# A change to a kernel

A Trainium2 kernel in raw Bass. Each change is traced through the code before it is run; then its result is given, and at the end why.

## The inputs

From the reference program:

~~~python
D_MODEL = 1024
BATCH = 1
SEQ = 512
DEPTH = 2
HEAD_DIM = 64
N_TOK_HEADS = 12
N_KV_HEADS = 3
GQA_GROUP = N_TOK_HEADS // N_KV_HEADS
N_MEM_HEADS = 4
N_MEM = 256
Q_W = N_TOK_HEADS * HEAD_DIM
KV_W = N_KV_HEADS * HEAD_DIM
QM_W = N_MEM_HEADS * HEAD_DIM
IN_W = Q_W + 2 * KV_W + QM_W
MIX_WIDTH = Q_W + QM_W
D_FF = -(-8 * D_MODEL // (3 * 256)) * 256
N_MIXERS = 3
BLOCK = 128
A_RADIUS = 128
C_GROUPS = ((128, 1), (512, 4), (2048, 16))
ROPE_THETA = 500000.0
ROPE_DIMS = HEAD_DIM // 4
AXIAL_THETA = 10000.0
GRID_W = 64
EPS = 1e-6
N_A = (DEPTH + 2) // N_MIXERS
N_B = (DEPTH + 1) // N_MIXERS
ATTN_SCALE = HEAD_DIM ** -0.5
DEPTH_2 = 1
RW_HEADS = 8
RW_HEAD_DIM = 64
RW_DIM = RW_HEADS * RW_HEAD_DIM
W_LORA = 64
A_LORA = 64
G_LORA = 128
GN_EPS = 64e-5
MLA_HEADS = 8
QK_NOPE = 64
QK_ROPE = 32
V_HEAD = 64
Q_LORA = 384
KV_LORA = 256
ROPE_THETA_2 = 10000.0
Q_BLOCK = 128
N_GROUPS = 4
EXPERTS_PER_GROUP = 8
N_EXPERTS = N_GROUPS * EXPERTS_PER_GROUP
TOP_K = 2
D_EXPERT = 256
def setup_inputs(seed=0):
    out = dict(first_inputs(seed))
    for name, value in second_inputs(seed + 1).items():
        if name != "x":
            out[name + "_2"] = value
    return out
def setup_inputs(seed=0):
    import zlib
    import numpy as np
    out = dict(_drawn_inputs(seed))
    spreads = {}
    factors = {'mem_norm_g': 2.865,
     'attn_sink': 8.0,
     'qk_norm_g': 7.762,
     'g_ffn_post': 2.87,
     'mix_norm_g_2': 5.446,
     'rw_w_up_2': 27.824,
     'rw_a0_2': 5.454,
     'rw_k_k_2': 24.824,
     'rw_k_a_2': 3.383,
     'rw_gn_w_2': 46.59,
     'rw_gn_b_2': 55.077,
     'mla_g_qa_2': 8.0,
     'mla_g_kva_2': 7.623,
     'ffn_norm_g_2': 14.521,
     'moe_b_group_2': 38.606,
     'moe_b_router_2': 44.701,
     'final_norm_g_2': 7.788}
    for name, (base, spread) in spreads.items():
        noise = np.random.default_rng([zlib.crc32(name.encode()), seed]).standard_normal(out[name].shape)
        drawn = base * np.exp(spread * noise) if base else spread * noise
        out[name] = __import__('jax').numpy.asarray(drawn.astype(out[name].dtype))
    for name, factor in factors.items():
        out[name] = (out[name] * factor).astype(out[name].dtype)
    return out
~~~

## The kernel

This version passes the check below. Parts that the changes do not touch are left out, as marked.

~~~python
from contextlib import ExitStack, nullcontext
import numpy as np
import concourse.bass as bass
from concourse import mybir
F32 = mybir.dt.float32
I32 = mybir.dt.int32
F32R = mybir.dt.float32r
U32 = mybir.dt.uint32
ALU = mybir.AluOpType
ACT = mybir.ActivationFunctionType
AX = mybir.AxisListType.X
P = 128
NT = 4
# ... lines 14 to 21 left out
CONST = {}
# ... lines 23 to 50 left out
    up = lambda n: (s // (2 * n) == t // (2 * n)) & (s % (2 * n) < n) & (t % (2 * n) >= n)
# ... lines 52 to 86 left out
    last = None
# ... lines 88 to 91 left out
    def up(self, *name):
        self.n += self.step
        self.at[name] = self.n
        self.by.last = (self.sem, self.n)
        return self.sem, self.step
# ... lines 97 to 99 left out
def build(nc, I, out, hn_scr, y_scr, x_scr, consts):
    with ExitStack() as ctx:
# ... lines 102 to 105 left out
        pe, vec, act, pool, queue = [Order() for _ in range(5)]
# ... lines 107 to 110 left out
        def place(name, col, n, dt=F32):
            assert 0 <= col and col + n <= AR_N, (name, col, n)
            if dt == F32:
                return arena[:, col:col + n]
            return nc.alloc_sbuf_tensor_at(name, [P, n], dt, offset=arena_at + 4 * col)[:, :]
# ... lines 116 to 121 left out
        X = i4(Xf)
# ... lines 123 to 126 left out
        C = place("C", top, NCONST)
        k_ = lambda n: C[:, CONST[n][0]:CONST[n][1]]
        ident = k_("ident")
# ... lines 130 to 137 left out
        st = place("st", st0, 900)
# ... lines 139 to 164 left out
        seat, freed = {}, [None] * 8
# ... lines 166 to 168 left out
        allb, mainb, sideb = Turn(range(8)), Turn(range(6)), Turn((6, 7))
        def bank(e, key, by, step, of=allb):
            b = of.ids[of.n % len(of.ids)]
            of.n += 1
            if freed[b] is not None:
                e.wait_ge(*freed[b][0][freed[b][1]])
            freed[b] = (by, step)
            seat[key if isinstance(key, tuple) else (key,)] = b
            return ps[b]
        held = lambda *key: ps[seat.get(key, 0) if Mark.counting else seat[key]]
        def mm(e, o, l, r, start, stop):
            return e.matmul(o, l, r, start=start, stop=stop, skip_group_check=True)
# ... lines 181 to 228 left out
        ZJ, MISCJ, CQJ, CKJ, QUJ, KVJ = (46, 47, 49, 50), 48, 51, 52, 53, 54
# ... lines 230 to 235 left out
        slot_done = {}
# ... lines 237 to 253 left out
        NORMS = dict(
# ... lines 255 to 258 left out
        NS = {tag: (small(4), small(4)) for tag in NORMS}
        p_norm, v_norm = mark("norm_turned", pe), mark("norm_step", vec)
        a_norm, g_pow = mark("norm_squared", act), mark("root_taken", pool)
        def a_norm_tile(e, tag, i):
            src, nt, D_, scr, g, dst = NORMS[tag]
# ... lines 264 to 268 left out
        def v_norm_tile(e, tag, i):
            src, nt, D_, scr, g, dst = NORMS[tag]
            ms, rs = [a[:, i:i + 1] for a in NS[tag]]
            e.wait_ge(*a_norm[tag, i])
            e.tensor_scalar(ms, ms, eps6, None, ALU.add).then_inc(*v_norm.up(tag, "ms", i))
# ... lines 274 to 281 left out
        def p_norm_tile(e, tag, i):
            src, nt, D_, scr, g, dst = NORMS[tag]
# ... lines 284 to 369 left out
        TM = place("TM", U0 + 9728, 1024)
# ... lines 371 to 429 left out
        def v_head_norm(e, i):
            H = QKV[:, i, 0:960].rearrange("p (h d) -> p h d", d=64)
            sq = PBf[:, 0:960].rearrange("p (h d) -> p h d", d=64)
            ms, rs = TM[:, 0:15], TM[:, 16:31]
# ... lines 434 to 456 left out
        def a_head_root(e, i):
            ms = TM[:, 0:15]
# ... lines 459 to 490 left out
        def p_scores(e, u):
            for h in range(4):
                by = (v_att, ("max", u["name"], h)) if u["mask"] is not None else (a_att, ("exp", u["name"], h))
                bk = bank(e, ("s", u["name"], h), *by)
                pairs = u["qk"](h)
# ... lines 496 to 637 left out
        def p_attention(e, l, names):
            us = [unit(*n) for n in names]
# ... lines 640 to 658 left out
        def v_attention(e, l, names, olds=None):
            us = [unit(*n) for n in names]
# ... lines 661 to 675 left out
        def a_attention(e, l, names):
            us = [unit(*n) for n in names]
# ... lines 678 to 720 left out
            e.tensor_tensor(HT[:, 4 * q:4 * q + 4, i * P:(i + 1) * P], k4(held(tag, "T", i, q)),
                            g[:, 4 * q:4 * q + 4].unsqueeze(2).broadcast_to((P, 4, P)), ALU.mult).then_inc(
                *v_post.up(*tag, "out", i, q))
# ... lines 724 to 807 left out
        def p_gate_up(e, l):
            hh = (k3(T16r), k3(HTr))
# ... lines 810 to 829 left out
                    e.scalar_tensor_tensor(TMPG[q], TMPG[q], 1.0, held("gu", l, c, q, 0), ALU.add, ALU.mult).then_inc(
                        *v_gu.up("t1", l, c, q))
                    e.wait_ge(*p_gu[l, c, q, 1])
                    e.wait_ge(*vec.last)
                    e.scalar_tensor_tensor(FT(2 * c + q), TMPG[q], 0.5, held("gu", l, c, q, 1), ALU.mult, ALU.mult).then_inc(
                        *v_gu.up("t2", l, c, q))
# ... lines 836 to 918 left out
        ZH, ZL = both("ZH", U0 + 7168, 4096), both("ZL", U0 + 11264, 4096)
        Z = k3(at("Z", 0, 7168))
# ... lines 921 to 923 left out
        def p_columns(e):
            first = p_rows(e, 0)
            hh = (k3(ZH[1]), k3(ZL[1]))
# ... lines 927 to 945 left out
        def v_columns(e):
# ... lines 947 to 961 left out
            for s4, (c0, nc_) in enumerate(ZC):
# ... lines 963 to 974 left out
                if s4 == 0:
                    e.wait_ge(*a_z["tanh", 13])
                    e.tensor_scalar(Z[:, 13, :], Z[:, 13, :], 0.5, 0.5, ALU.mult, ALU.add).then_inc(*v_z.up("g"))
            for _ in first:
                pass
        def a_columns(e):
            first = a_rows(e, 0)
            for q in range(4):
                c = slice(1024 * q, 1024 * q + 1024)
                e.wait_ge(*v_half["zh", q])
                e.activation(ZH[1][:, c], ZH[0][:, c], ACT.Copy).then_inc(*a_half.up("zh", q))
            seen = 0
            for s4, (c0, nc_) in enumerate(ZC):
                for q in range(nc_):
# ... lines 989 to 997 left out
                    e.activation(ZI[:, c % 2, 1:513], held("z", c), ACT.Copy).then_inc(*a_z.up("zi", c))
# ... lines 999 to 1001 left out
                if s4 == 0:
                    e.wait_ge(*v_z["z", 13])
                    e.activation(Z[0:64, 12, :], Z[0:64, 12, :], ACT.Tanh).then_inc(*a_z.up("tanh", 12))
                    e.activation(Z[:, 13, :], Z[:, 13, :], ACT.Tanh, scale=0.5).then_inc(*a_z.up("tanh", 13))
            for _ in first:
                pass
        zorder = [c0 + q for c0, nc_ in ZC for q in range(nc_)]
        before_c = {c: [d for d in zorder[:x] if d % 2 == c % 2][-1] for x, c in enumerate(zorder) if x >= 2}
        p_rw, v_rw, a_rw, g_rw = [mark(n, o) for n, o in (
            ("rw_bank", pe), ("rw_step", vec), ("rw_moved", act), ("rw_mask", pool))]
        v4 = lambda ap: ap.rearrange("p (m n) -> p m n", m=4)
        i8 = lambda ap: ap.rearrange("p (i n) -> p i n", i=8)
        by_half = lambda ap, cc: ap.rearrange("p (m c n) -> p m c n", c=2, n=64)[:, :, cc, :]
        SETS = []
        for q, base_ in enumerate((place("SET0", 0, 2560), at("SET1", 7168, 2560))):
            SETS.append((v4(base_[:, 0:1024]), base_[:, 1024:1536], base_[:, 1536:2048], base_[:, 2048:2560], small(8)))
        y_, yc, q_ = [place(n, 2560 + 512 * q, 512) for q, n in enumerate(("yv", "yc", "yq"))]
        o_ = [9728]
# ... lines 1020 to 1029 stand in the diff
        LEVELS = (2, 4, 8, 16, 32)
        misc = slot(MISCJ)
        wu, au, gu = misc[0:64, 0:512], misc[64:128, 0:512], misc[:, 512:1024]
# ... lines 1033 to 1038 stand in the diff
            loaded(e, MISCJ)
            e.wait_ge(*v_z["g"])
            bk = bank(e, ("w", j), a_rw, ("w", j), sideb)
            mm(e, bk, wu[:, cs], Z[0:64, 12, :], True, True).then_inc(*p_rw.up("w", j))
            bk = bank(e, ("a", j), a_rw, ("a", j), sideb)
            mm(e, bk, au[:, cs], Z[64:128, 12, :], True, True).then_inc(*p_rw.up("a", j))
# ... lines 1045 to 1049 left out
            bk = bank(e, ("kk", j), v_rw, ("kkmax", j), sideb)
            mm(e, bk, k_("bones"), D_[3], True, True).then_inc(*p_rw.up("kk", j))
            for _ in range(8):
                yield
            e.wait_ge(*v_rw["rk", j])
            bk = bank(e, ("bon", j), v_rw, ("ready", j), sideb)
            mm(e, bk, k_("bones"), T1, True, True).then_inc(*p_rw.up("bon", j))
            yield
        def a_rows(e, j):
            js, BON = slice(j, j + 1), SETS[j % 2][3]
# ... lines 1060 to 1062 left out
            e.activation(T0, held("w", j), ACT.Tanh, bias=w0h[:, js], scale=0.5).then_inc(*a_rw.up("w", j))
            e.wait_ge(*p_rw["a", j])
            e.activation(T4, held("a", j), ACT.Tanh, bias=a0h[:, js], scale=0.5).then_inc(*a_rw.up("a", j))
            yield
            yield
            e.wait_ge(*v_rw["scan", j])
            e.activation(T2, T1, ACT.Exp).then_inc(*a_rw.up("up", j))
            e.activation(T3, T1, ACT.Exp, scale=-1.0).then_inc(*a_rw.up("down", j))
            e.wait_ge(*v_rw["shift", j])
            e.activation(T0, T0, ACT.Exp).then_inc(*a_rw.up("e0", j))
# ... lines 1073 to 1076 left out
            e.activation(BON, BON, ACT.Sqrt).then_inc(*a_rw.up("kk", j))
            for _ in range(8):
                yield
        def v_rows(e, j):
            ARt, KH, BH, BON, Wc = SETS[j % 2]
            r_, k0_, v_ = Z[:, j, :], Z[:, 4 + j, :], Z[:, 8 + j, :]
            js = slice(j, j + 1)
            yield
            e.wait_ge(*a_rw["w", j])
            e.tensor_scalar(T0, T0, C1, C1, ALU.mult, ALU.add).then_inc(*v_rw.up("w", j))
            e.wait_ge(*vec.last)
            e.tensor_tensor_scan(T1, k_("keep"), T0, 0.0, ALU.mult, ALU.add).then_inc(*v_rw.up("scan", j))
# ... lines 1089 to 1092 left out
            e.wait_ge(*a_rw["a", j])
# ... lines 1094 to 1096 left out
            e.tensor_tensor(BON, T5, T5, ALU.mult).then_inc(*v_rw.up("kk2", j))
# ... lines 1098 to 1100 left out
            e.tensor_scalar(BON, held("kk", j), 1e-24, None, ALU.max).then_inc(*v_rw.up("kkmax", j))
            yield
            yield
            e.wait_ge(*a_rw["kk", j])
            e.reciprocal(BON, BON).then_inc(*v_rw.up("kkr", j))
            yield
            e.wait_ge(*vec.last)
            e.tensor_tensor(T5, T5, BON, ALU.mult).then_inc(*v_rw.up("kkn", j))
            e.wait_ge(*a_rw["e0", j])
            e.wait_ge(*vec.last)
            e.scalar_tensor_tensor(ARt[:, :, 0:128], v4(T0), -1.0, v4(T5), ALU.mult, ALU.mult).then_inc(*v_rw.up("at", j))
            yield
            e.tensor_tensor(ARt[:, :, 128:256], v4(T2), v4(r_), ALU.mult).then_inc(*v_rw.up("rt", j))
# ... lines 1114 to 1121 left out
            e.tensor_tensor(KH, T0, T3, ALU.mult).then_inc(*v_rw.up("kh", j))
            e.tensor_tensor(BH, T5, T3, ALU.mult).then_inc(*v_rw.up("bh", j))
            yield
            e.tensor_copy(Wc, T2.rearrange("p (c n) -> p c n", n=64)[:, :, 63]).then_inc(*v_rw.up("wc", j))
            e.scalar_tensor_tensor(T1, r_, gcol("rw_r_k_2")[:, js], T0, ALU.mult, ALU.mult).then_inc(*v_rw.up("rk", j))
# ... lines 1127 to 1134 stand in the diff
            yield
            e.wait_ge(*v_rw["sq", j])
            bk = bank(e, ("var", j), v_rw, ("var", j), sideb)
# ... lines 1138 to 1145 stand in the diff
            yield
            e.wait_ge(*v_rw["var", j])
            e.activation(q_, q_, ACT.Sqrt).then_inc(*a_rw.up("dev", j))
            for _ in range(4):
                yield
        def v_group_norm(e, j):
            BON, js = SETS[j % 2][3], slice(j, j + 1)
            yield
            e.wait_ge(*p_rw["mean", j])
            e.tensor_tensor(yc, y_, held("mean", j), ALU.subtract).then_inc(*v_rw.up("yc", j))
            e.wait_ge(*vec.last)
            e.tensor_tensor(q_, yc, yc, ALU.mult).then_inc(*v_rw.up("sq", j))
            yield
            e.wait_ge(*p_rw["var", j])
            e.tensor_scalar(q_, held("var", j), 64e-5, None, ALU.add).then_inc(*v_rw.up("var", j))
            yield
            yield
            e.wait_ge(*a_rw["dev", j])
            e.reciprocal(q_, q_).then_inc(*v_rw.up("rdev", j))
            yield
            e.wait_ge(*vec.last)
            e.tensor_tensor(yc, yc, q_, ALU.mult).then_inc(*v_rw.up("yn", j))
            e.wait_ge(*vec.last)
            e.tensor_scalar(yc, yc, gcol("rw_gn_w_2")[:, js], gcol("rw_gn_b_2")[:, js], ALU.mult, ALU.add).then_inc(
                *v_rw.up("yw", j))
            yield
            e.wait_ge(*vec.last)
            e.tensor_tensor(yc, yc, BON, ALU.add).then_inc(*v_rw.up("yb", j))
# ... lines 1174 to 1197 stand in the diff
                for m in range(4):
                    t = tr(e, bk[:, m * P:(m + 1) * P], src(m))
                t.then_inc(*p_rw.up("T", j, x))
            yield
            bk = bank(e, ("us", j), a_rw, ("us", j), mainb)
            e.wait_ge(*v_rw["gm", j, 7])
            e.wait_ge(*a_rw["T", j, 0])
            for it in range(8):
# ... lines 1206 to 1211 stand in the diff
                for q in range(2):
                    bk = bank(e, ("t1", j, lv, q), a_rw, ("t1", j, lv, q), mainb)
                    e.wait_ge(*(v_rw["x", j, lv - 1, 2 * q + 1] if lv else v_rw["x0", j, q]))
                    for r in range(4):
# ... lines 1216 to 1222 stand in the diff
                    for r in range(2):
                        it = 2 * q + r
                        if n < 32:
# ... lines 1226 to 1269 stand in the diff
                    t = mm(e, bk[hs, 0:64], Fm[hs, c * 64:c * 64 + 64], Sst[hs, c * 64:c * 64 + 64], True, True)
                t.then_inc(*p_rw.up("st", j, c))
# ... lines 1272 to 1289 stand in the diff
                    e.wait_ge(*v_rw["gm", j, 7])
                if lv >= 2:
                    e.wait_ge(*p_rw["t1", j, lv - 2, 1])
                elif j:
# ... lines 1294 to 1389 stand in the diff
        QS = at("QS", 8832, 3072).rearrange("p (i h d) -> p i h d", i=4, h=8)
        QTh, KTh = [at(n, c, 2048).rearrange("p (h t) -> p h t", h=4) for n, c in (("QTh", 11904), ("KTh", 13952))]
        VV = at("VV", 22016, 2048).rearrange("p (i h d) -> p i h d", i=4, h=8)
        TMP = at("TMP", 26112, 512)
        GX = both("GX", 0, 4096)
        YR = Z[:, 0:4, :]
        posf = small(4)
# ... lines 1397 to 1403 stand in the diff
                for i in range(NT):
                    bk = bank(e, (name, i), even(i), (name, i))
# ... lines 1406 to 1411 stand in the diff
                    p_norm_tile(e, tag, i)
            loaded(e, QUJ)
            w = slot_w(768, 0, 3)(slot(QUJ))
            e.wait_ge(*v_norm["qd", "out", 3, 0])
            for i in range(NT):
                for h in range(2):
                    bk = bank(e, ("qu", i, h), even(h), ("qu", i, h))
                    for k in range(3):
                        t = mm(e, bk[:, 0:384], QDT[:, k, i * P:(i + 1) * P], w[:, k, 384 * h:384 * h + 384], k == 0, k == 2)
                    t.then_inc(*p_la.up("qu", i, h))
            slot_done[QUJ] = (p_la, ("qu", 3, 1))
            loaded(e, KVJ)
            w = slot_w(1024, 0, 2)(slot(KVJ))
            e.wait_ge(*v_norm["kd", "out", 3, 0])
            for i in range(NT):
                for h in range(2):
                    bk = bank(e, ("kv", i, h), a_la, ("v", i, h))
                    for k in range(2):
                        t = mm(e, bk, KDT[:, k, i * P:(i + 1) * P], w[:, k, 512 * h:512 * h + 512], k == 0, k == 1)
                    t.then_inc(*p_la.up("kv", i, h))
            slot_done[KVJ] = (p_la, ("kv", 3, 1))
            for g in range(2):
                for s, src in ((0, QS), (1, KF)):
                    for h in range(4):
                        bk = bank(e, ("hT", g, s, h), even(h), ("hT", g, s, h))
                        e.wait_ge(*v_la["kf"])
                        for i in range(4):
                            t = tr(e, bk[0:96, i * P:(i + 1) * P], src[:, i, 4 * g + h, :])
                        t.then_inc(*p_la.up("hT", g, s, h))
# ... lines 1441 to 1454 stand in the diff
                    if tag == "kd":
                        e.wait_ge(*p_norm["qd", i, 0])
                    a_norm_tile(e, tag, i)
            for i in range(NT):
                e.wait_ge(*p_la["qu", i, 0])
                e.activation(QS[:, i, 0:4, :], held("qu", i, 0)[:, 0:384].rearrange("p (h d) -> p h d", h=4),
                             ACT.Copy).then_inc(*a_la.up("qu", i, 0))
            for i in range(NT):
                for h in range(2):
                    e.wait_ge(*p_la["kv", i, h])
                    b4 = held("kv", i, h).rearrange("p (h d) -> p h d", h=4)
                    e.activation(KF[:, i, 4 * h:4 * h + 4, 0:64], b4[:, :, 0:64], ACT.Copy).then_inc(*a_la.up("k", i, h))
                    e.activation(VV[:, i, 4 * h:4 * h + 4, :], b4[:, :, 64:128], ACT.Copy).then_inc(*a_la.up("v", i, h))
            for q in range(4):
                a_split(e, GX, chunk(1024 * q), "gx", q)
            for g in range(2):
                for s, dst in ((0, QTh), (1, KTh)):
                    for h in (0, 2):
                        e.wait_ge(*p_la["hT", g, s, h])
# ... lines 1474 to 1480 stand in the diff
                return v_la.up(name)
            e.wait_ge(*d_small["all"])
            e.wait_ge(*a_rw["e0", 3])
# ... lines 1484 to 1486 left out
            e.tensor_tensor(a3(ang), posf.unsqueeze(2).broadcast_to((P, 4, 16)), k_("invf").unsqueeze(1).broadcast_to((P, 4, 16)),
# ... lines 1488 to 1506 left out
            e.tensor_tensor(nn, nn, ang, ALU.max).then_inc(*mk)
# ... lines 1508 to 1516 stand in the diff
            for i in range(NT):
                e.wait_ge(*p_la["qu", i, 1])
                e.tensor_copy(QS[:, i, 4:8, :], held("qu", i, 1)[:, 0:384].rearrange("p (h d) -> p h d", h=4)).then_inc(
                    *v_la.up("qu", i, 1))
            e.wait_ge(*p_la["ck", 3])
# ... lines 1522 to 1524 left out
            cb = lambda ap, h: a3(ap).unsqueeze(2).broadcast_to((P, 4, h, 16))
            qv = lambda ap: ap.rearrange("p (i h c) -> p i h c", i=4, h=8)
            e.wait_ge(*a_la["v", 3, 1])
            v_rotate(e, v_la, QS[:, :, :, 64:80], QS[:, :, :, 80:96], QS[:, :, :, 64:80], QS[:, :, :, 80:96],
                     cb(cosm, 8), cb(sinm, 8), qv(HL[1][:, 0:512]), qv(HL[0][:, 0:512]), "rope", "q")
            v_rotate(e, v_la, CK[:, :, 256:272], CK[:, :, 272:288], CK[:, :, 256:272], CK[:, :, 272:288],
                     a3(cosm), a3(sinm), a3(TMP[:, 320:384]), a3(TMP[:, 384:448]), "rope", "k")
            e.wait_ge(*vec.last)
            e.tensor_copy(KF[:, :, :, 64:96], CK[:, :, 256:288].unsqueeze(2).broadcast_to((P, 4, 8, 32))).then_inc(*v_la.up("kf"))
            for g in range(2):
                for s, dst in ((0, QTh), (1, KTh)):
                    for h in (1, 3):
                        e.wait_ge(*p_la["hT", g, s, h])
                        e.tensor_copy(dst[0:96, h, :], held("hT", g, s, h)[0:96, :]).then_inc(*v_la.up("hT", g, s, h))
# ... lines 1539 to 1545 left out
        def p_branches(e):
            hh = (k3(GX[1]), k3(HTr))
            e.wait_ge(*v_rw["yr", 3])
# ... lines 1549 to 1611 left out
        def v_hn_turn(e, i):
            fng = gcol("ffn_norm_g_2")
            for q in range(2):
                e.wait_ge(*p_ou["hn", i, q])
                e.tensor_tensor(HT[:, 4 * q:4 * q + 4, i * P:(i + 1) * P], k4(held("hn", i, q)),
                                fng[:, 4 * q:4 * q + 4].unsqueeze(2).broadcast_to((P, 4, P)), ALU.mult).then_inc(
# ... lines 1618 to 1638 left out
        def v_out_stage(e):
# ... lines 1640 to 1642 left out
            for h in range(2):
                if h == 0:
                    v_take(e, OUTJ(1), 4096)
                for i in range(NT):
                    xs = X[:, i, 512 * h:512 * h + 512]
                    e.wait_ge(*p_ou["ou", h, i])
                    e.tensor_tensor(xs, xs, held("ou", h, i), ALU.add).then_inc(*v_ou.up("x", h, i))
# ... lines 1650 to 1762 left out
        def v_router(e):
# ... lines 1764 to 1771 left out
            two = lambda ap: ap.unsqueeze(1).broadcast_to((P, 2, 4, 32))
# ... lines 1773 to 1959 left out
        def a_expert_down(e, n):
            e.wait_ge(*p_mo["aT", n])
            e.activation(AT_[n % 2], held("aT", n)[:, 0:256].rearrange("p (k t) -> p k t", k=2), ACT.Copy).then_inc(
# ... lines 1963 to 1966 left out
            e.activation(YB[n % 2][:, 0:512], held("y", n, 0), ACT.Copy).then_inc(*a_mo.up("y", n, 0))
# ... lines 1968 to 2001 left out
                    e.sem_inc(m.sem, m.at.get(("last",), 0) - m.at["first",])
# ... lines 2003 to 2088 left out
        def tensor(e):
# ... lines 2090 to 2094 left out
            for l in range(2):
# ... lines 2096 to 2103 left out
                p_attention(e, l, order_of(l))
                p_wo(e, l)
# ... lines 2106 to 2114 stand in the diff
            experts(e, (p_mo,), x=p_expert_x, up=p_expert_up, down=p_expert_down)
        def vector(e):
# ... lines 2117 to 2120 left out
            for l in range(2):
# ... lines 2122 to 2138 left out
                v_attention(e, l, order_of(l))
                v_wo(e, l)
# ... lines 2141 to 2148 stand in the diff
            experts(e, (v_mo,), x=v_expert_x, up=v_expert_up, down=v_expert_down)
            v_final(e)
        def scalar(e):
# ... lines 2152 to 2154 left out
            for l in range(2):
# ... lines 2156 to 2171 left out
                a_attention(e, l, order_of(l))
                a_wo(e, l)
# ... lines 2174 to 2181 stand in the diff
            experts(e, (a_mo, *d_y), up=a_expert_up, down=a_expert_down)
            a_final(e)
        def gpsimd(e):
            e.memset(nhalf, -0.5).then_inc(*g_pow.up("half"))
            e.wait_ge(*g_pow["half"])
            def norm(tag):
                for i in range(NORMS[tag][1]):
                    g_root(e, NS[tag][0][:, i:i + 1], NS[tag][1][:, i:i + 1], v_norm[tag, "ms", i], tag, i)
# ... lines 2190 to 2251 left out
~~~

## The check

Each version is built for the chip and then run in the instruction-level simulator with its race detector on. The run must end, and the outputs must be finite and agree with the reference within bounds. A version can fail by a data race, a semaphore race, a deadlock, NaN or inf, wrong values, a read of memory that it has not written, or a refusal by the build. The simulator fills memory that was never written with NaN and refuses most reads of bytes that still belong to an earlier tile.

## Change 1, to the kernel above

~~~diff
--- before.py
+++ after.py
@@ -1020,10 +1020,12 @@
         def buf(name, n):
             o_[0] += n
             return at(name, o_[0] - n, n)
-        Vt, Kt, Bt, At = [v4(buf(n, 512)) for n in ("Vt", "Kt", "Bt", "At")]
-        GM, XX = i8(buf("GM", 4096)), i8(buf("XX", 2048))
+        Vt0, Kt, Bt = [v4(buf(n, 512)) for n in ("Vt", "Kt", "Bt")]
+        VT = [Vt0, v4(place("Vt1", 9216, 512))]
+        GMS = [i8(buf("GM0", 4096)), i8(place("GM1", 16384, 4096))]
+        XX, AU = i8(buf("XX", 2048)), i8(buf("AU", 1024))
         LM = [i8(buf(f"LM{x}", 1024)) for x in range(2)]
-        T1b, PP, Us, Q2 = i8(buf("T1b", 1024)), i8(buf("PP", 1024)), i8(buf("Us", 512)), v4(buf("Q2", 512))
+        T1b, PP, Q2 = i8(buf("T1b", 1024)), i8(buf("PP", 1024)), v4(buf("Q2", 512))
         Fm, Ec, Sst = buf("Fm", 512), buf("Ec", 512), buf("Sst", 512)
         T0, T1, T2, T3, T4, T5 = [buf(f"T{x}", 512) for x in range(6)]
         C1 = -0.5 * float(np.exp(-0.5))
@@ -1033,6 +1035,7 @@
         def item(it):
             hh, m = it // 4, it % 4
             return m, hh, slice(64 * hh, 64 * hh + 64)
+        pairs = [(m, m + 4) for m in range(4)]
         def p_rows(e, j):
             D_ = SETS[j % 2]
             cs = slice(j * P, (j + 1) * P)
@@ -1127,8 +1130,10 @@
             yield
             e.wait_ge(*p_rw["bon", j])
             e.tensor_tensor(BON, held("bon", j), v_, ALU.mult).then_inc(*v_rw.up("ready", j))
+        def p_gate(e, j, of):
+            bk = bank(e, ("gate", j), v_rw, ("yr", j), of)
+            mm(e, bk, gu[:, j * P:(j + 1) * P], Z[:, 13, :], True, True).then_inc(*p_rw.up("gate", j))
         def p_group_norm(e, j):
-            cs = slice(j * P, (j + 1) * P)
             e.wait_ge(*v_rw["y", j])
             bk = bank(e, ("mean", j), v_rw, ("yc", j), sideb)
             mm(e, bk, k_("bmean"), y_, True, True).then_inc(*p_rw.up("mean", j))
@@ -1138,8 +1143,8 @@
             mm(e, bk, k_("bmean"), q_, True, True).then_inc(*p_rw.up("var", j))
             for _ in range(4):
                 yield
-            bk = bank(e, ("gate", j), v_rw, ("yr", j), sideb)
-            mm(e, bk, gu[:, cs], Z[:, 13, :], True, True).then_inc(*p_rw.up("gate", j))
+            if j < 3:
+                p_gate(e, j, sideb)
             yield
         def a_group_norm(e, j):
             yield
@@ -1174,24 +1179,24 @@
             e.wait_ge(*p_rw["gate", j])
             e.wait_ge(*vec.last)
             e.tensor_tensor(Z[:, j, :], yc, held("gate", j), ALU.mult).then_inc(*v_rw.up("yr", j))
-        def p_chunks(e, j):
+        def p_front(e, j):
             ARt, KH, BH, BON, Wc = SETS[j % 2]
-            v_ = Z[:, 8 + j, :]
+            GM, Vt, v_ = GMS[j % 2], VT[j % 2], Z[:, 8 + j, :]
             e.wait_ge(*v_rw["ready", j])
-            for it in range(8):
-                m, hh, hs = item(it)
-                ms = slice(m * P, (m + 1) * P)
-                bk = bank(e, ("gm", j, it), v_rw, ("gm", j, it), mainb)
-                mm(e, bk[:, 0:256], BH[hs, ms], ARt[hs, m, :], True, True)
-                mm(e, bk[:, 256:512], KH[hs, ms], ARt[hs, m, :], True, True).then_inc(*p_rw.up("gm", j, it))
-                if it % 2:
-                    yield
-            for q in range(2):
-                bk = bank(e, ("low", j, q), v_rw, ("low", j, q), mainb)
-                for r in range(4):
-                    m, hh, hs = item(4 * q + r)
-                    t = mm(e, bk[:, r * P:(r + 1) * P], ARt[hs, m, 0:128], BH[hs, m * P:(m + 1) * P], True, True)
-                t.then_inc(*p_rw.up("low", j, q))
+            for two in pairs:
+                bks = [bank(e, ("gm", j, it), v_rw, ("gm", j, it), mainb) for it in two]
+                for x, L in ((0, BH), (256, KH)):
+                    for it, bk in zip(two, bks):
+                        m, hh, hs = item(it)
+                        t = mm(e, bk[:, x:x + 256], L[hs, m * P:(m + 1) * P], ARt[hs, m, :], True, True)
+                t.then_inc(*p_rw.up("gm", j, two[0]))
+                yield
+            bks = [bank(e, ("low", j, q), v_rw, ("low", j, q), mainb) for q in range(2)]
+            for two in pairs:
+                for q, it in enumerate(two):
+                    m, hh, hs = item(it)
+                    t = mm(e, bks[q][:, m * P:(m + 1) * P], ARt[hs, m, 0:128], BH[hs, m * P:(m + 1) * P], True, True)
+            t.then_inc(*p_rw.up("low", j))
             for x, src in enumerate((lambda m: v_[:, m * P:(m + 1) * P], lambda m: KH[:, m * P:(m + 1) * P],
                                      lambda m: BH[:, m * P:(m + 1) * P], lambda m: ARt[:, m, 0:128])):
                 bk = bank(e, ("T", j, x), a_rw, ("T", j, x), mainb)
@@ -1206,6 +1211,47 @@
                 m, hh, hs = item(it)
                 t = mm(e, bk[:, it * 64:it * 64 + 64], GM[:, it, 256:384], Vt[:, m, hs], True, True)
             t.then_inc(*p_rw.up("us", j))
+            yield
+        def a_front(e, j):
+            for _ in range(4):
+                yield
+            halves_of = lambda ap: ap.rearrange("p (m h n) -> p m h n", m=4, h=2)
+            for x, dst in enumerate((VT[j % 2], Kt, Bt)):
+                e.wait_ge(*p_rw["T", j, x])
+                e.activation(dst, v4(held("T", j, x)), ACT.Copy).then_inc(*a_rw.up("T", j, x))
+            e.wait_ge(*p_rw["T", j, 3])
+            e.activation(AU.rearrange("p (h m) n -> p m h n", h=2)[:, :, :, 0:64], halves_of(held("T", j, 3)), ACT.Copy).then_inc(
+                *a_rw.up("T", j, 3))
+            yield
+            e.wait_ge(*p_rw["us", j])
+            e.activation(AU[:, :, 64:128], i8(held("us", j)), ACT.Copy).then_inc(*a_rw.up("us", j))
+            yield
+        def v_front(e, j):
+            GM = GMS[j % 2]
+            if j > 1:
+                e.wait_ge(*p_rw["y", j - 2])
+            for two in pairs:
+                e.wait_ge(*p_rw["gm", j, two[0]])
+                for it in two:
+                    e.tensor_tensor(GM[:, it, :], held("gm", j, it), k_("mgram"), ALU.mult).then_inc(*v_rw.up("gm", j, it))
+                yield
+            bc = lambda n: k_(n).unsqueeze(1).broadcast_to((P, 4, P))
+            e.wait_ge(*p_rw["low", j])
+            if j:
+                e.wait_ge(*p_rw["pp", j - 1, 1])
+            for q in range(2):
+                xs, xt = XX[:, 4 * q:4 * q + 4, 0:128], XX[:, 4 * q:4 * q + 4, 128:256]
+                e.tensor_tensor(xs, v4(held("low", j, q)), bc("low1"), ALU.mult).then_inc(*v_rw.up("low", j, q))
+                if q == 0:
+                    e.wait_ge(*v_rw["gm", j, 7])
+                e.tensor_tensor(xt, GM[:, 4 * q:4 * q + 4, 0:128], bc("up1"), ALU.mult).then_inc(*v_rw.up("up", j, q))
+                e.wait_ge(*vec.last)
+                e.tensor_tensor(xs, xs, bc("ident"), ALU.add).then_inc(*v_rw.up("xs", j, q))
+                e.tensor_tensor(xt, xt, bc("ident"), ALU.add).then_inc(*v_rw.up("x0", j, q))
+            yield
+            yield
+        def p_middle(e, j):
+            GM, Vt = GMS[j % 2], VT[j % 2]
             for lv, n in enumerate(LEVELS):
                 x = lv % 2
                 e.wait_ge(*g_rw["lm", j, lv])
@@ -1216,7 +1262,7 @@
                         it = 4 * q + r
                         t = mm(e, bk[:, r * P:(r + 1) * P], LM[x][:, it, :], XX[:, it, 0:128], True, True)
                     t.then_inc(*p_rw.up("t1", j, lv, q))
-                yield
+                    yield
                 for q in range(4):
                     bk = bank(e, ("x", j, lv, q), v_rw, ("x", j, lv, q), mainb)
                     e.wait_ge(*a_rw["t1", j, lv, q // 2])
@@ -1226,44 +1272,97 @@
                             mm(e, bk[:, r * 256:r * 256 + 128], XX[:, it, 128:256], T1b[:, it, :], True, True)
                         t = mm(e, bk[:, r * 256 + 128:r * 256 + 256], T1b[:, it, :], XX[:, it, 128:256], True, True)
                     t.then_inc(*p_rw.up("x", j, lv, q))
-                    if q == 1:
+                    if q % 2:
                         yield
-            e.wait_ge(*a_rw["T", j, 3])
+            e.wait_ge(*a_rw["us", j])
             for q in range(2):
                 bk = bank(e, ("pp", j, q), a_rw, ("pp", j, q), mainb)
                 e.wait_ge(*v_rw["x", j, 4, 2 * q + 1])
-                if q == 0:
-                    e.wait_ge(*a_rw["us", j])
                 for r in range(4):
                     it = 4 * q + r
+                    t = mm(e, bk[:, r * P:r * P + 128], XX[:, it, 128:256], AU[:, it, :], True, True)
+                t.then_inc(*p_rw.up("pp", j, q))
+            yield
+            rows_of = (slice(0, 64), slice(64, 128))
+            fb = [bank(e, ("f", j, cc), v_rw, ("f", j, cc), mainb) for cc in range(2)]
+            e.wait_ge(*a_rw["pp", j, 1])
+            for two in pairs:
+                for cc, cr in enumerate(rows_of):
+                    for it in two:
+                        m, hh, hs = item(it)
+                        t = mm(e, fb[cc][hs, m * 64:m * 64 + 64], PP[cr, it, 0:64], Bt[cr, m, hs], True, True)
+            t.then_inc(*p_rw.up("f", j))
+            yield
+            eb_ = [bank(e, ("e", j, cc), v_rw, ("e", j, cc), mainb) for cc in range(2)]
+            for two in pairs:
+                for cc, cr in enumerate(rows_of):
+                    for it in two:
+                        m, hh, hs = item(it)
+                        mm(e, eb_[cc][hs, m * 64:m * 64 + 64], Bt[cr, m, hs], PP[cr, it, 64:128], True, False)
+                for cc, cr in enumerate(rows_of):
+                    for it in two:
+                        m, hh, hs = item(it)
+                        t = mm(e, eb_[cc][hs, m * 64:m * 64 + 64], Kt[cr, m, hs], Vt[cr, m, hs], False, True)
+            t.then_inc(*p_rw.up("e", j))
+            bk = bank(e, ("q2", j), v_rw, ("q2", j), mainb)
+            for two in pairs:
+                for it in two:
                     m, hh, hs = item(it)
-                    mm(e, bk[:, r * P:r * P + 64], XX[:, it, 128:256], At[:, m, hs], True, True)
-                    t = mm(e, bk[:, r * P + 64:r * P + 128], XX[:, it, 128:256], Us[:, it, :], True, True)
-                t.then_inc(*p_rw.up("pp", j, q))
-            yield
+                    t = mm(e, bk[hs, m * P:(m + 1) * P], PP[:, it, 0:64], GM[:, it, 128:256], True, True)
+            t.then_inc(*p_rw.up("q2", j))
+            yield
+        def a_middle(e, j):
+            for lv in range(5):
+                for q in range(2):
+                    e.wait_ge(*p_rw["t1", j, lv, q])
+                    e.activation(T1b[:, 4 * q:4 * q + 4, :], v4(held("t1", j, lv, q)), ACT.Copy).then_inc(
+                        *a_rw.up("t1", j, lv, q))
+                    yield
+                yield
+                yield
+            for q in range(2):
+                e.wait_ge(*p_rw["pp", j, q])
+                e.activation(PP[:, 4 * q:4 * q + 4, :], v4(held("pp", j, q)), ACT.Copy).then_inc(*a_rw.up("pp", j, q))
+            yield
+            yield
+            yield
+        def v_middle(e, j):
+            ARt, KH, BH, BON, Wc = SETS[j % 2]
+            for lv, n in enumerate(LEVELS):
+                yield
+                yield
+                for q in range(4):
+                    a0_ = 0 if n < 32 else 128
+                    xs = XX[:, 2 * q:2 * q + 2, a0_:256]
+                    e.wait_ge(*p_rw["x", j, lv, q])
+                    if q == 0:
+                        e.wait_ge(*vec.last)
+                    e.tensor_tensor(xs, xs, held("x", j, lv, q).rearrange("p (i n) -> p i n", i=2)[:, :, a0_:256],
+                                    ALU.add).then_inc(*v_rw.up("x", j, lv, q))
+                    if q % 2:
+                        yield
+            yield
+            e.wait_ge(*p_rw["f", j])
             for cc in range(2):
-                cr = slice(64 * cc, 64 * cc + 64)
-                bk = bank(e, ("f", j, cc), v_rw, ("f", j, cc), mainb)
-                for it in range(8):
-                    m, hh, hs = item(it)
-                    if cc == 0 and it % 4 == 0:
-                        e.wait_ge(*a_rw["pp", j, it // 4])
-                    t = mm(e, bk[hs, m * 64:m * 64 + 64], PP[cr, it, 0:64], Bt[cr, m, hs], True, True)
-                t.then_inc(*p_rw.up("f", j, cc))
-                bk = bank(e, ("e", j, cc), v_rw, ("e", j, cc), mainb)
-                for it in range(8):
-                    m, hh, hs = item(it)
-                    mm(e, bk[hs, m * 64:m * 64 + 64], Bt[cr, m, hs], PP[cr, it, 64:128], True, False)
-                    t = mm(e, bk[hs, m * 64:m * 64 + 64], Kt[cr, m, hs], Vt[cr, m, hs], False, True)
-                t.then_inc(*p_rw.up("e", j, cc))
-                yield
-            bk = bank(e, ("q2", j), v_rw, ("q2", j), mainb)
-            for it in range(8):
-                m, hh, hs = item(it)
-                t = mm(e, bk[hs, m * P:(m + 1) * P], PP[:, it, 0:64], GM[:, it, 128:256], True, True)
-            t.then_inc(*p_rw.up("q2", j))
+                e.tensor_tensor(by_half(Fm, cc), held("f", j, cc)[:, 0:256].rearrange("p (m n) -> p m n", m=4),
+                                k_("ident64").unsqueeze(1).broadcast_to((P, 4, 64)), ALU.add).then_inc(*v_rw.up("f", j, cc))
+            yield
+            e.wait_ge(*p_rw["e", j])
+            for cc in range(2):
+                e.tensor_tensor(by_half(Ec, cc), held("e", j, cc)[:, 0:256].rearrange("p (m n) -> p m n", m=4),
+                                Wc.rearrange("p (m c) -> p m c", c=2)[:, :, cc:cc + 1].broadcast_to((P, 4, 64)),
+                                ALU.mult).then_inc(*v_rw.up("e", j, cc))
+            e.wait_ge(*vec.last)
+            e.tensor_copy(Sst[:, 64:128], Ec[:, 0:64]).then_inc(*v_rw.up("st", j, 0))
+            e.wait_ge(*p_rw["q2", j])
+            e.tensor_tensor(Q2, v4(held("q2", j)), ARt[:, :, 128:256], ALU.add).then_inc(*v_rw.up("q2", j))
+            yield
+        def p_scan(e, j):
+            GM, Vt = GMS[j % 2], VT[j % 2]
+            if j == 3:
+                p_gate(e, j, mainb)
             for c in range(1, 7):
-                bk = bank(e, ("st", j, c), v_rw, ("st", j, c), mainb)
+                bk = bank(e, ("st", j, c), v_rw, ("st", j, c), sideb if j == 3 else mainb)
                 e.wait_ge(*v_rw["st", j, c - 1])
                 for hh in range(2):
                     hs = slice(64 * hh, 64 * hh + 64)
@@ -1272,18 +1371,39 @@
                 yield
             bk = bank(e, ("y", j), v_rw, ("y", j), mainb)
             e.wait_ge(*v_rw["st", j, 6])
-            for it in range(8):
-                m, hh, hs = item(it)
+            for two in pairs:
+                m = two[0]
                 ms = slice(m * P, (m + 1) * P)
-                mm(e, bk[hs, ms], PP[:, it, 64:128], GM[:, it, 128:256], True, False)
-                t = mm(e, bk[hs, ms], Vt[:, m, hs], GM[:, it, 384:512], False, True)
+                for it in two:
+                    mm(e, bk[item(it)[2], ms], PP[:, it, 64:128], GM[:, it, 128:256], True, False)
+                for it in two:
+                    hs = item(it)[2]
+                    t = mm(e, bk[hs, ms], Vt[:, m, hs], GM[:, it, 384:512], False, True)
                 for cc in range(2):
                     c = 2 * m + cc
-                    if c:
-                        t = mm(e, bk[hs, c * 64:c * 64 + 64], Sst[hs, c * 64:c * 64 + 64], Q2[hs, m, cc * 64:cc * 64 + 64],
-                               False, True)
+                    for it in two:
+                        hs = item(it)[2]
+                        if c:
+                            t = mm(e, bk[hs, c * 64:c * 64 + 64], Sst[hs, c * 64:c * 64 + 64], Q2[hs, m, cc * 64:cc * 64 + 64],
+                                   False, True)
             t.then_inc(*p_rw.up("y", j))
+            yield
+        def a_scan(e, j):
+            for _ in range(7):
+                yield
+        def v_scan(e, j):
+            Wc = SETS[j % 2][4]
+            for c in range(1, 7):
+                e.wait_ge(*p_rw["st", j, c])
+                e.wait_ge(*vec.last)
+                e.scalar_tensor_tensor(Sst[:, c * 64 + 64:c * 64 + 128], held("st", j, c)[:, 0:64], Wc[:, c:c + 1],
+                                       Ec[:, c * 64:c * 64 + 64], ALU.mult, ALU.add).then_inc(*v_rw.up("st", j, c))
+                yield
+            e.wait_ge(*p_rw["y", j])
+            e.tensor_copy(y_, held("y", j)).then_inc(*v_rw.up("y", j))
+            yield
         def g_masks(e, j):
+            GM = GMS[j % 2]
             for lv, n in enumerate(LEVELS):
                 x = lv % 2
                 if lv == 0:
@@ -1294,96 +1414,22 @@
                     e.wait_ge(*p_rw["t1", j - 1, 4 if lv == 0 else 3, 1])
                 e.tensor_tensor(LM[x], GM[:, :, 0:128], k_(f"up{n}").unsqueeze(1).broadcast_to((P, 8, P)),
                                 ALU.mult).then_inc(*g_rw.up("lm", j, lv))
-        def a_chunks(e, j):
-            for _ in range(4):
-                yield
-            for x, dst in enumerate((Vt, Kt, Bt, At)):
-                e.wait_ge(*p_rw["T", j, x])
-                e.activation(dst, v4(held("T", j, x)), ACT.Copy).then_inc(*a_rw.up("T", j, x))
-            yield
-            e.wait_ge(*p_rw["us", j])
-            e.activation(Us, i8(held("us", j)), ACT.Copy).then_inc(*a_rw.up("us", j))
-            for lv in range(5):
-                for q in range(2):
-                    e.wait_ge(*p_rw["t1", j, lv, q])
-                    e.activation(T1b[:, 4 * q:4 * q + 4, :], v4(held("t1", j, lv, q)), ACT.Copy).then_inc(
-                        *a_rw.up("t1", j, lv, q))
-                yield
-                yield
-            for q in range(2):
-                e.wait_ge(*p_rw["pp", j, q])
-                e.activation(PP[:, 4 * q:4 * q + 4, :], v4(held("pp", j, q)), ACT.Copy).then_inc(*a_rw.up("pp", j, q))
-            for _ in range(9):
-                yield
-        def v_chunks(e, j):
-            ARt, KH, BH, BON, Wc = SETS[j % 2]
-            if j:
-                e.wait_ge(*p_rw["y", j - 1])
-            for it in range(8):
-                e.wait_ge(*p_rw["gm", j, it])
-                e.tensor_tensor(GM[:, it, :], held("gm", j, it), k_("mgram"), ALU.mult).then_inc(*v_rw.up("gm", j, it))
-                if it % 2:
-                    yield
-            bc = lambda n: k_(n).unsqueeze(1).broadcast_to((P, 4, P))
-            for q in range(2):
-                xs, xt = XX[:, 4 * q:4 * q + 4, 0:128], XX[:, 4 * q:4 * q + 4, 128:256]
-                e.wait_ge(*p_rw["low", j, q])
-                e.tensor_tensor(xs, v4(held("low", j, q)), bc("low1"), ALU.mult).then_inc(*v_rw.up("low", j, q))
-                if q == 0:
-                    e.wait_ge(*v_rw["gm", j, 7])
-                e.tensor_tensor(xt, GM[:, 4 * q:4 * q + 4, 0:128], bc("up1"), ALU.mult).then_inc(*v_rw.up("up", j, q))
-                e.wait_ge(*vec.last)
-                e.tensor_tensor(xs, xs, bc("ident"), ALU.add).then_inc(*v_rw.up("xs", j, q))
-                e.tensor_tensor(xt, xt, bc("ident"), ALU.add).then_inc(*v_rw.up("x0", j, q))
-            yield
-            for lv, n in enumerate(LEVELS):
-                yield
-                for q in range(4):
-                    a0_ = 0 if n < 32 else 128
-                    xs = XX[:, 2 * q:2 * q + 2, a0_:256]
-                    e.wait_ge(*p_rw["x", j, lv, q])
-                    if q == 0:
-                        e.wait_ge(*vec.last)
-                    e.tensor_tensor(xs, xs, held("x", j, lv, q).rearrange("p (i n) -> p i n", i=2)[:, :, a0_:256],
-                                    ALU.add).then_inc(*v_rw.up("x", j, lv, q))
-                    if q == 1:
-                        yield
-            yield
-            for cc in range(2):
-                e.wait_ge(*p_rw["f", j, cc])
-                e.tensor_tensor(by_half(Fm, cc), held("f", j, cc)[:, 0:256].rearrange("p (m n) -> p m n", m=4),
-                                k_("ident64").unsqueeze(1).broadcast_to((P, 4, 64)), ALU.add).then_inc(*v_rw.up("f", j, cc))
-                e.wait_ge(*p_rw["e", j, cc])
-                e.tensor_tensor(by_half(Ec, cc), held("e", j, cc)[:, 0:256].rearrange("p (m n) -> p m n", m=4),
-                                Wc.rearrange("p (m c) -> p m c", c=2)[:, :, cc:cc + 1].broadcast_to((P, 4, 64)),
-                                ALU.mult).then_inc(*v_rw.up("e", j, cc))
-                yield
-            e.wait_ge(*p_rw["q2", j])
-            e.tensor_tensor(Q2, v4(held("q2", j)), ARt[:, :, 128:256], ALU.add).then_inc(*v_rw.up("q2", j))
-            e.wait_ge(*vec.last)
-            e.tensor_copy(Sst[:, 64:128], Ec[:, 0:64]).then_inc(*v_rw.up("st", j, 0))
-            for c in range(1, 7):
-                e.wait_ge(*p_rw["st", j, c])
-                e.wait_ge(*vec.last)
-                e.scalar_tensor_tensor(Sst[:, c * 64 + 64:c * 64 + 128], held("st", j, c)[:, 0:64], Wc[:, c:c + 1],
-                                       Ec[:, c * 64:c * 64 + 64], ALU.mult, ALU.add).then_inc(*v_rw.up("st", j, c))
-                yield
-            e.wait_ge(*p_rw["y", j])
-            e.tensor_copy(y_, held("y", j)).then_inc(*v_rw.up("y", j))
-        def recurrence(e, chunks, group_norm, rows):
+        def together(main, other):
+            for _ in main:
+                next(other, None)
+            for _ in other:
+                pass
+        def recurrence(e, front, middle, scan, group_norm, rows):
+            for _ in front(e, 0):
+                pass
             for j in range(4):
                 def side(j=j):
                     if j:
                         yield from group_norm(e, j - 1)
                     if j < 3:
                         yield from rows(e, j + 1)
-                other = side()
-                for _ in chunks(e, j):
-                    next(other, None)
-                for _ in other:
-                    pass
-            for _ in group_norm(e, 3):
-                pass
+                together(middle(e, j), side())
+                together(scan(e, j), front(e, j + 1) if j < 3 else iter(()))
         p_la, v_la, a_la = mark("la_bank", pe), mark("la_step", vec), mark("la_moved", act)
         KF = at("KF", 3200, 3072).rearrange("p (i h d) -> p i h d", i=4, h=8)
         YMT = k3(at("YMT", 6272, 2048))
@@ -1397,7 +1443,7 @@
         ang, nn, cosm, sinm = [TMP[:, 64 * q:64 * q + 64] for q in range(4)]
         a3 = lambda ap: ap.rearrange("p (i c) -> p i c", i=4)
         even = lambda n: a_la if n % 2 == 0 else v_la
-        def p_latent(e):
+        def p_latent(e, other):
             for name, j_, n, x in (("cq", CQJ, 384, 0), ("ck", CKJ, 288, 0)):
                 loaded(e, j_)
                 w = slot_w(n)(slot(j_))
@@ -1406,6 +1452,7 @@
                     for k in range(8):
                         t = mm(e, bk[:, 0:n], HT[:, k, i * P:(i + 1) * P], w[:, k, :], k == 0, k == 7)
                     t.then_inc(*p_la.up(name, i))
+                    next(other, None)
                 slot_done[j_] = (p_la, (name, 3))
             for tag in ("qd", "kd"):
                 for i in range(NT):
@@ -1441,14 +1488,16 @@
                 e.wait_ge(*a_la["hT", g, 1, 2])
                 e.wait_ge(*v_la["hT", g, 1, 3])
                 p_attention(e, 2, order_of(2, g))
-        def a_latent(e):
+        def a_latent(e, other):
             e.wait_ge(*v_la["ang"])
             e.activation(sinm, ang, ACT.Sin).then_inc(*a_la.up("sin"))
             e.activation(cosm, nn, ACT.Sin).then_inc(*a_la.up("cos"))
             for name, dst, n in (("cq", CQ, 384), ("ck", CK, 288)):
-                for i in (0, 2):
-                    e.wait_ge(*p_la[name, i])
-                    e.activation(dst[:, i, :], held(name, i)[:, 0:n], ACT.Copy).then_inc(*a_la.up(name, i))
+                for i in range(NT):
+                    if i % 2 == 0:
+                        e.wait_ge(*p_la[name, i])
+                        e.activation(dst[:, i, :], held(name, i)[:, 0:n], ACT.Copy).then_inc(*a_la.up(name, i))
+                    next(other, None)
             for tag in ("qd", "kd"):
                 for i in range(NT):
                     e.wait_ge(*even(i)["ck" if tag == "kd" else "cq", i])
@@ -1474,7 +1523,7 @@
                         e.activation(dst[0:96, h, :], held("hT", g, s, h)[0:96, :], ACT.Copy).then_inc(
                             *a_la.up("hT", g, s, h))
                 a_attention(e, 2, order_of(2, g))
-        def v_latent(e):
+        def v_latent(e, other):
             ni = TMP[:, 256:320].bitcast(I32)
             def step(name="step"):
                 e.wait_ge(*vec.last)
@@ -1508,9 +1557,11 @@
             mk = step("ang")
             e.tensor_scalar(nn, nn, -1.0, float(np.pi / 2), ALU.mult, ALU.add).then_inc(*mk)
             for name, dst, n in (("cq", CQ, 384), ("ck", CK, 288)):
-                for i in (1, 3):
-                    e.wait_ge(*p_la[name, i])
-                    e.tensor_copy(dst[:, i, :], held(name, i)[:, 0:n]).then_inc(*v_la.up(name, i))
+                for i in range(NT):
+                    if i % 2:
+                        e.wait_ge(*p_la[name, i])
+                        e.tensor_copy(dst[:, i, :], held(name, i)[:, 0:n]).then_inc(*v_la.up(name, i))
+                    next(other, None)
             for tag in ("qd", "kd"):
                 for i in range(NT):
                     v_norm_tile(e, tag, i)
@@ -2106,9 +2157,10 @@
                 p_gate_up(e, l)
                 p_down(e, l)
             p_columns(e)
-            recurrence(e, p_chunks, p_group_norm, p_rows)
-            slot_done[MISCJ] = (p_rw, ("gate", 3))
-            p_latent(e)
+            recurrence(e, p_front, p_middle, p_scan, p_group_norm, p_rows)
+            slot_done[MISCJ] = slot_done[MISCJ + 2] = (p_rw, ("y", 3))
+            allb.n = seat["gate", 3] + 1
+            p_latent(e, p_group_norm(e, 3))
             p_branches(e)
             p_out(e)
             p_router(e)
@@ -2141,8 +2193,8 @@
                 v_gate_up(e, l)
                 v_down(e, l)
             v_columns(e)
-            recurrence(e, v_chunks, v_group_norm, v_rows)
-            v_latent(e)
+            recurrence(e, v_front, v_middle, v_scan, v_group_norm, v_rows)
+            v_latent(e, v_group_norm(e, 3))
             v_branches(e)
             v_out_stage(e)
             v_router(e)
@@ -2174,8 +2226,8 @@
                 a_gate_up(e, l)
                 a_down(e, l)
             a_columns(e)
-            recurrence(e, a_chunks, a_group_norm, a_rows)
-            a_latent(e)
+            recurrence(e, a_front, a_middle, a_scan, a_group_norm, a_rows)
+            a_latent(e, a_group_norm(e, 3))
             a_branches(e)
             a_out_stage(e)
             a_router(e)
~~~

### Trace

1. Hunks in order.
- 1020: `GM` and `Vt` are doubled by j%2, with `Vt1` placed at 9216 (512 columns) and `GM1` at 16384 (4096 columns). `At` and `Us` merge into `AU`.
- 1033: `pairs` = (m, m+4).
- 1127 to 1143: `p_gate` is split out; gate 3 leaves `p_group_norm`.
- 1174: `p_front` opens two "gm" banks and two "low" banks together, with one mark per pair.
- 1206: `a_front`, `v_front`, `p_middle` are added.
- 1216 to 1226: yields move; "pp" reads `AU`; "f" and "e" are interleaved over banks `fb`, `eb_`; `a_middle`, `v_middle`, `p_scan` are added.
- 1272: the "y" matmuls are interleaved; `a_scan`, `v_scan` are added.
- 1294: `recurrence` runs middle beside side, then scan(j) beside front(j+1).
- 1397 to 1508: group norm 3 is stepped inside the latent loops.
- 2106 onward: the new calls, `slot_done`, `allb.n`.

2. Space. The old `buf` run: 2048+4096+2048+2048+1024+1024+512+512+1536+3072 = 17920. The new run: 1536+4096+2048+1024+2048+1024+1024+512+1536+3072 = 17920, so T0 to T5 keep their places. `Vt1` and `GM1` use arena columns. Of the printed arena placements, SET0 at 0 to 2560 and y_, yc, q_ at 2560 to 4096 are clear of them. U0 and the places of HT and the weight slots are left out, so that overlap cannot be formed.

3. Yield counts. Front: p 4+1+1 = 6, a 4+1+1 = 6, v 4+2 = 6. Middle: p 5×4+3 = 23, a 5×4+3 = 23, v 5×4+3 = 23. Scan: 7 each. The three engines interleave in step.

4. Does the rotation of `mainb` close a cycle in scan(j) beside front(j+1)? With st1 on bank 0 for j<3: gm0=1, gm4=2, st2=3, gm1=4, gm5=5, st3=0, gm2=1, gm6=2, st4=3, gm3=4, gm7=5, st5=0, low0=1, low1=2, T0=3, T1=4, T2=5, T3=0, st6=1, us=2, y=3. The vector order is st1, gm0/4, st2, gm1/5, and so on to st5, low, st6, y. Bank T3 waits on v st5, which needs only p st5, issued earlier. st6 waits on v low0, which needs p "low" and p "pp" of j, both earlier. y waits on a T0. Every freeing step depends on PE work already issued, so no cycle forms.

5. Middle: t1q0=0, t1q1=1, x0 to x3 = 2 to 5 per level, then pp0, pp1, f0, f1, e0, e1, and q2 on the bank of pp0, which a "pp" frees. `fb` waits on v x(4,0) and x(4,1), issued before `p_rw["f", j]` is waited for. This closes.

6. `AU` write of j+1 against the "pp" read of j. `a_front` waits `p_rw["T", j+1, 3]`, which is a later count on the same PE semaphore than "pp" j. The Trainium skill, "TensorE: Matmul & The Clock Gate", states that matmuls start and end in program order, so "pp" j, and "f" and "e" j that read Kt and Bt, are done. The reader waits `a_rw["us", j]`, marked after ("T", j, 3) on the scalar queue. Layout: `it` = 4h+m under "p (h m) n", matching `item`, and columns 0:64 then 64:128 reproduce the old At and Us halves of PP.

7. `GM`, `Vt`, `XX`. `v_front` waits `p_rw["y", j - 2]` before rewriting GMS[j%2]. The Pool read of that buffer in `g_masks` is followed by PE "t1" waits on `g_rw["lm"]`, all earlier than y. VT[j%2] is written after p T(j), later than y(j-2). XX is rewritten after `p_rw["pp", j - 1, 1]`, and pp itself waited on v x(4,3). T1b of j+1 follows p t1 j+1, later than every reader. PP of j+1 follows p pp j+1, later than y j. All ordered.

8. SETS against the side stream. rows(j+1) writes SETS[(j+1)%2] during middle(j). Its earlier readers: front(j-1) on PE, the Q2 and Ec ops and `v_scan` of j-1 on the vector queue, and BON in group_norm(j-1), which `side` runs first. `together` drains the side before scan, so v "ready" j+1 is issued before p_front(j+1) waits for it. The vector stream has `wait_ge(*vec.last)` steps between these; the heads of `v_rows` at lines 1089 to 1096 are left out.

9. Are Fm and Q2 written before PE reads them? `p_scan` waits `v_rw["st", j, 0]`, marked after both "f" marks, so Fm is covered. Q2 now comes after st0, but y waits `v_rw["st", j, 6]`, a higher count. Ec is read by the copy after `vec.last`. Sst[64:128] of j+1 is written after p "e" j+1, later than y j. The scan steps each carry `vec.last`.

10. Accumulation in `eb_`. For pair (m, m+4) and bank cc, the two starts write partitions 0:64 and 64:128. The Trainium skill, "PSUM — Partial Sum Buffer", says a first matmul clears the written-bits of the whole bank only on the quadrants it writes, and leaves data. Quadrants 0-1 and 2-3 are disjoint, so neither start spoils the other, and the two accumulating matmuls add. The next pair's start clears bits of finished columns only. In "y" the same holds: start on both halves, accumulate Vt, then Sst into columns c×64 inside `ms`, whose bits are set. m=0 skips c=0 as `if c` demands.

11. Row tiles into one bank. That page warns that different row tiles of one tiling mode writing one bank and quadrant collide. In "gm" and "low", hs=0:64 goes to one bank and hs=64:128 to the other. In "f" and "e", cr picks the bank. In "st", and in the `Sst` matmuls of "y", row half hs writes output half hs, so their quadrants differ. No bank and quadrant shared by two row tiles of one tiling mode arises.

12. Gate 3. It takes a `mainb` bank G, freed by v ("yr", 3). For j=3 the st steps use `sideb`, and only y takes G+1, so G is not met again in the scan. `allb.n` = G+1, so cq0..3 and ck0..3 take G+1 to G+8 mod 8; ck3 lands on G. It waits on v yr3. `v_group_norm` has 6 yields, so yr is issued on the 7th `next`, after i=2 of ck, before the vector copy of ck3. No cycle here.

13. Banks 6 and 7 shared by mean, var and the latent banks. `sideb` count: 4 per rows, 3 per group norm 0 to 2, six st steps: 16+9+6 = 31, so mean3 takes 7 and var3 takes 6, if the left-out lines add none. The PE order is cq0, mean, cq1, var, cq2, and onward. G=4: cq0=5, mean=7, cq1=6, var=6 waits on v cq1. The vector order is yield, cq1, then yc and sq, so cq1 is issued first. cq2=7 waits on v yc, issued after cq1. G=5: cq0=6, cq1=7 waits on v yc, but the vector queue issues the cq1 copy first, which would hang. So G must be counted. The printed `mainb` takes before gate 3: fronts 4×15 = 60, middles 4×37 = 148, scans 3×7 = 21, total 229, and 229 mod 6 = 1. If the left-out lines add none, G=1: cq0..3 = 2,3,4,5; ck0=6 waits on v var (3rd next), ck1=7 on yc. Both come before the vector copy of ck1. cq0=2 waits on v y3. The hang case is avoided.

14. Vector ops of group norm 3 sit between latent copies; each carries its own wait. `a_rw["dev", 3]` is issued on the 2nd scalar `next`, after v var, which needs p var, which needs v sq, issued after cq1. No cycle. CQ and CK placements, and the use of the key `MISCJ + 2`, are left out.

15. Weighing. No printed line yields a certain fault. The riskiest new access is the long hold of bank G by gate 3; `allb.n = seat["gate", 3] + 1`, with G=1 on the printed count, closes it. The remaining risk is a data race from `GM1`, `Vt1` or early CQ writes overlapping live buffers placed in left-out lines. The forecast is a pass.

Verdict before the run: it passes the check (chance of passing: 66 in 100).

### Result

The version passed the check. It also gave the right result on a Trainium2 chip.

## Why change 1 passed

A near version deadlocked:

~~~text
DeadlockException: Deadlock detected!
simulate(): machine quiescent with 30 timeline(s) still parked — deadlock:
  core 0 I-13972: parked on SemWait { wait: SyncWait { sync_type: semaphore, id: 136, ant_name: Some("rw_bank"), wait_mode: sem_ge_imm, wait_value: Some(233), wait_reg: None }, receive_overhead_ns: 11 }
  core 0 I-16502: parked on SemWait { wait: SyncWait { sync_type: semaphore, id: 141, ant_name: Some("la_step"), wait_mode: sem_ge_imm, wait_value: Some(12), wait_reg: None }, receive_overhead_ns: 8 }
[cut]
~~~

From that version to this one:

~~~diff
--- before.py
+++ after.py
@@ -1363,5 +1363,5 @@
                 p_gate(e, j, mainb)
             for c in range(1, 7):
-                bk = bank(e, ("st", j, c), v_rw, ("st", j, c), mainb)
+                bk = bank(e, ("st", j, c), v_rw, ("st", j, c), sideb if j == 3 else mainb)
                 e.wait_ge(*v_rw["st", j, c - 1])
                 for hh in range(2):
@@ -2160,4 +2160,5 @@
             recurrence(e, p_front, p_middle, p_scan, p_group_norm, p_rows)
             slot_done[MISCJ] = slot_done[MISCJ + 2] = (p_rw, ("y", 3))
+            allb.n = seat["gate", 3] + 1
             p_latent(e, p_group_norm(e, 3))
             p_branches(e)
~~~

The fragile place is the PSUM bank of gate 3. `p_scan` takes it from `mainb` through `p_gate(e, j, mainb)`. Only the vector step `("yr", 3)` frees it, and that step follows `("y", 3)`. The rule comes from the code: `bank` makes the next taker of a bank wait for the step that frees it.

`mainb` has six banks. In the near version the six "st" steps also draw from it, so `("st", 3, 6)` returns to the gate bank and waits for `yr`. `yr` needs `y`, and `y` needs that state step.

The message fits. The printed `rw_bank` marks up to `("st", 3, 6)` are rows 16, fronts 40, middles 140, group norms 9, scans 21, gate 1 and states 6, total 233. I-13972 waits for 233, so it is likely the wait in `v_scan`. I-16502 on `la_step` is likely `e.wait_ge(*v_la["ang"])`, which the stopped vector queue has not reached.

`sideb if j == 3 else mainb` removes the cycle: only `y` follows the gate in `mainb`.

`allb.n = seat["gate", 3] + 1` guards the same bank afterwards. The eighth latent take, ck 3, is the first to return to it, and `yr` is issued on the seventh `next`, before the vector copy of ck 3. Dropping that line alone: not run.

The trace in hindsight. Step 12 decided it: with the state steps on `sideb`, the gate bank is not met again in the scan. Step 15 credits `allb.n`, while the near run's count of 233 points to the `sideb` choice.

Step 14 is false in "on the 2nd scalar `next`": `a_group_norm` yields twice first, so `dev` is issued on the third.

Step 13's G=1 (229 mod 6) and its banks 7 and 6 recount correctly, but assume that left-out lines take nothing from `mainb` or `sideb`. Steps 2, 8 and 14 also left placements or waits to left-out lines. The pass shows that none of these, including the places of `GM1`, `Vt1` and CQ, led to a hang, a race or wrong values; it does not show the value of G.

To carry over. When a change takes a PSUM bank early from a rotation and frees it late, count the takes from every rotation containing that bank until it comes round again. Check that the freeing step does not depend on the instruction that takes it next.
